# A change to a kernel

A Trainium2 kernel in Tile for eight cores. Each change is traced through the code before it is run; then its result is given, and at the end why.

## The inputs

From the reference program:

~~~python
D_MODEL = 1024
BATCH = 1
SEQ = 256
DEPTH = 2
GRID_W = 64
CTX_LEN = 256
N_BRANCH = 4
WA = 256
CONF_K = 31
NA_HEADS = 4
NA_HEAD_DIM = 64
WB = NA_HEADS * NA_HEAD_DIM
NA_WIN_ROWS = 8
NA_WIN_COLS = 16
ATTN_SCALE = NA_HEAD_DIM ** -0.5
WC = 256
SC_K = 3
WD = 256
HY_ORDER = 2
HY_SHORT_K = 3
HY_PE_BANDS = 16
HY_PE_DIM = 1 + 2 * HY_PE_BANDS
HY_FILT_HID = 64
HY_FAST_DECAY = 0.3
HY_SLOW_DECAY = 1.5
HY_DECAY_TARGET = 1e-2
D_FF = 2816
N_MOD = 9
LN_EPS = 1e-5
ALPHA = (2 * DEPTH) ** 0.25
BETA = (8 * DEPTH) ** -0.25
OFF_A = 0
OFF_Q = OFF_A + 2 * WA
OFF_K = OFF_Q + WB
OFF_V = OFF_K + WB
OFF_SB = OFF_V + WB
OFF_SC = OFF_SB + WC
OFF_SX = OFF_SC + WC
OFF_HV = OFF_SX + WC
OFF_G = OFF_HV + (1 + HY_ORDER) * WD
P_IN = OFF_G + N_BRANCH * D_MODEL
kernel_name = 'hybrid_conv_na_hyena_diffusion_block'
~~~

## The kernel

This version passes the check below. Parts that the changes do not touch are left out, as marked.

~~~python
import math
import ml_dtypes
import numpy as np
import concourse.bass as bass
from concourse import mybir
from concourse.dve_ops import TENSOR_ADD_SAT
BF = mybir.dt.bfloat16
F32 = mybir.dt.float32
I32 = mybir.dt.int32
ALU = mybir.AluOpType
ACTF = mybir.ActivationFunctionType
AX = mybir.AxisListType
G = [list(range(8))]
ALL = ("core_a", "core_b", "hbm")
D = 1024
# ... lines 16 to 38 left out
def _consts():
# ... lines 40 to 42 left out
    P = np.cos(ang)
    Q = -np.sin(ang)
    alt = (-1.0) ** t
    Qn = Q.copy()
    Qn[:, 0] = alt
    fc = np.concatenate([P, Qn], 1).reshape(2, 128, 4, 128).transpose(1, 0, 2, 3)
    Px = P[:, :128].copy()
    Px[:, 0] = alt
    Qx = Q[:, :128].copy()
# ... lines 52 to 55 left out
    icp = (w[:, None] * P.T) / 512
    icq = (2 * Q.T) / 512
# ... lines 58 to 91 left out
def kernel(tc, ins, outs):
    nc = tc.nc
    C = {k: nc.inline_tensor(v, name="cst_" + k) for k, v in _consts().items()}
# ... lines 95 to 97 left out
    V, A, T, P = nc.vector, nc.scalar, nc.tensor, nc.gpsimd
    flow = {"n": 0, "q": [], "after": None}
    def depend(inst, on):
        tc.add_manual_dep(inst.ins, on.ins.name, mybir.DependencyInfo(mybir.DependencyClass.Sync, mybir.DependencyReason.DATA), reason="pacing")
# ... lines 102 to 114 left out
    with es:
        wp = es.enter_context(tc.sbuf_pool(name="wp", bufs=1))
        kp = es.enter_context(tc.sbuf_pool(name="kp", bufs=1))
        wk = es.enter_context(tc.sbuf_pool(name="wk", bufs=1))
        pm = es.enter_context(tc.psum_pool(name="pm", bufs=5))
        pq = es.enter_context(tc.psum_pool(name="pq", bufs=3))
        def mm_tile(name):
            return pm.tile([128, 512], F32, name=name, tag="mm")
        def sm_tile(name):
            return pq.tile([128, 512], F32, name=name, tag="sm")
        def dbg(name, ap, shape, dt):
            if DBG is not None:
# ... lines 127 to 133 stand in the diff
        dma(out=cst[0:8, :], in_=ins["c"][0, :].rearrange("(k p) -> k p", p=128))
        dma(out=cst[8:16, :], in_=ins["c_ctx"][:].rearrange("(k p) -> k p", p=128))
        ident = kp.tile([128, 128], BF, name="ident")
        dma(out=ident[:], in_=C["ident"][:, :])
        epsr = kp.tile([2, 128], BF, name="epsr")
        A.dma_start(out=epsr[:], in_=C["eps"][:, :])
        wma, wmb, SA, SB = {}, {}, {}, {}
        win, wo2, wA, wD, wC, wv, wg, wcf = {}, {}, {}, {}, {}, {}, {}, {}
# ... lines 142 to 158 left out
        def load_params(l, part=2):
            b_in = ins["b_in"]
            pdma, pp = (P.dma_start, pid_p) if l == 0 else (dma, pid)
            if part != 1:
# ... lines 163 to 174 left out
            if part == 0:
# ... lines 176 to 194 left out
        def load_ffn(l, i):
            t = wp.tile([128, 8, 2, HID], BF, name=f"win{l}{i}", tag="win", bufs=2)
# ... lines 197 to 201 left out
        def load_wo2(l, i):
            o = wp.tile([128, 3, D], BF, name=f"wo2{l}{i}", tag="wo2", bufs=2)
# ... lines 204 to 207 left out
        def load_mix(l):
# ... lines 209 to 226 left out
            wg[l] = wp.tile([128, 8, 4, 128], BF, name=f"wg{l}", tag="wg")
# ... lines 228 to 236 left out
            wout[l] = wp.tile([128, D], BF, name=f"wout{l}", tag="wout")
# ... lines 238 to 250 left out
        P.memset(onesf[:], 1.0)
        onerow = kp.tile([1, 128], BF, name="onerow")
        P.memset(onerow[:], 1.0)
# ... lines 254 to 256 left out
        def load_filt(l):
            pdma, pp = (P.dma_start, pid_p) if l == 0 else (dma, pid)
            if l == 0:
                pdma(out=zt[:], in_=C["z"][:, :])
                pdma(out=dec[:].rearrange("p a b c -> p (a b c)"),
                    in_=C["dec"][:, :, :, :, :].rearrange("p r a b c -> p r (a b c)")[:, bass.ds(pp, 1), :].rearrange("p r f -> p (r f)"))
# ... lines 263 to 285 left out
        def alltoall(dst, src, stream, pat):
            with tc.collective(replica_groups=G, shared_outs=[dst], sems=1, stream=stream) as cc:
                (r,) = cc.sems
                inc = cc.remote_dma_broadcast_einops(dst, src, remote_sem=r, rearrange=pat)
                cc.wait_inc(r, inc, acquire=[dst])
            return cc.last_trigger
        PA, PB = {}, {}
        PM = {}
        def prep_bmod(l):
            PM[l] = kp.tile([128, 16], F32, name=f"PM{l}")
            ps = pq.tile([128, 1024], BF, name="psp", tag="sm")
            T.transpose(ps[:, 0:16], SM[l][:], ident[0:16, 0:16])
            V.tensor_copy(out=PM[l][:], in_=ps[:, 0:16])
        def prep_pa(l):
            PA[l] = kp.tile([128, 128], F32, name=f"PA{l}")
            ps = pq.tile([128, 1024], BF, name="psp", tag="sm")
            T.transpose(ps[:, 0:128], SA[l][:], ident[:])
            V.tensor_copy(out=PA[l][:], in_=ps[:, 0:128])
        def prep_pb(l):
            PB[l] = kp.tile([128, 32], F32, name=f"PB{l}")
            ps = pq.tile([128, 1024], BF, name="psp", tag="sm")
            T.transpose(ps[:, 128:160], SB[l][:], ident[0:32, 0:32])
            V.tensor_copy(out=PB[l][:], in_=ps[:, 128:160])
        xf = {}
        ps = pq.tile([128, 1024], BF, name="psx", tag="sm")
        for k in range(8):
            T.transpose(ps[:, 64 * k : 64 * k + 64], xrow[:, 128 * k : 128 * k + 128], ident[0:64, 0:64])
        T.transpose(ps[:, 512:528], cst[:], ident[0:16, 0:16])
        for s in range(2):
            xf[s] = wk.tile([128, 8, 32], F32, name=f"x0{s}", tag=f"xn{s}")
# ... lines 316 to 323 left out
        mods, trig = {}, {}
        def mod_part(l, which):
            wt, nt, c0 = (wma[l], 2, 0) if which == 0 else (wmb[l], 7, 2)
            ps = sm_tile("psmod")
            for t in range(nt):
                for k in range(8):
                    T.matmul(ps[:, 2 * t : 2 * t + 2], lhsT=wt[:, k, 128 * t : 128 * t + 128], rhs=sv[:, k, :], start=(k == 0), stop=(k == 7))
            own = kp.tile([128, nt, 2], F32, name=f"mown{l}{which}")
            V.tensor_tensor(out=own[:], in0=ps[:, 0 : 2 * nt].rearrange("p (t s) -> p t s", s=2),
                            in1=PM[l][:, c0 : c0 + nt].unsqueeze(2).to_broadcast([128, nt, 2]), op=ALU.add)
            full = kp.tile([128, 8, nt * 2], F32, name=f"mall{l}{which}")
            trig["mod", l, which] = gather(full[:], own[:].rearrange("p t s -> p (t s)"), "m", "R p f -> S p R f")
            return full
        derived = {}
        def prep_mod_a(l):
            mods[l, 0] = mod_part(l, 0)
            derive_a(l)
        def derive_a(l):
            m = mods[l, 0][:].rearrange("p r (j s) -> p (r j) s", s=2)
            sc = kp.tile([128, 8, 2], F32, name=f"sc0{l}")
            V.tensor_scalar(out=sc[:], in0=m[:, 8:16, :], scalar1=1.0, scalar2=None, op0=ALU.add)
            for s in range(2):
                derived[l, "sh0", s] = m[:, 0:8, s]
                derived[l, "sc0", s] = sc[:, :, s]
        def prep_mod_b(l):
            mods[l, 1] = mod_part(l, 1)
            derive_b(l)
        def derive_b(l):
            m = mods[l, 1][:].rearrange("p r (j s) -> p (r j) s", s=2)
            q = kp.tile([128, 6, 8, 2], F32, name=f"scb{l}")
            for i, (mi, mul, add) in enumerate([(2, 0.25, 0.0), (4, 1.0, 1.0), (5, 0.5, 0.0), (7, 1.0, 1.0), (8, 0.25, 0.0)]):
                V.tensor_scalar(out=q[:, i], in0=m[:, (mi - 2) * 8 : (mi - 2) * 8 + 8, :], scalar1=mul, scalar2=add, op0=ALU.mult, op1=ALU.add)
            V.tensor_tensor(out=q[:, 5], in0=m[:, 24:32, :], in1=PA[l][:, 48:56].unsqueeze(2).to_broadcast([128, 8, 2]), op=ALU.mult)
            for s in range(2):
                derived[l, "g2", s] = q[:, 0, :, s]
                derived[l, "sc1", s] = q[:, 1, :, s]
                derived[l, "sh1", s] = m[:, 8:16, s]
                derived[l, "g5", s] = q[:, 2, :, s]
                derived[l, "sc2", s] = q[:, 3, :, s]
                derived[l, "sh2", s] = m[:, 32:40, s]
                derived[l, "g8", s] = q[:, 4, :, s]
                derived[l, "bo5", s] = q[:, 5, :, s]
# ... lines 366 to 407 left out
        def modulate_gather(s, xn, sc, sh, dst):
            m, r = stats(xn, ones1, 8, s)
            h = wk.tile([128, 8, 32], BF, name="h", tag=f"h{s}")
            li = affine(h[:], xn, m, r, sc, sh, s)
            tg = gather(dst, h[:].rearrange("p k t -> p (k t)"), f"s{s}", "R p f -> S p R f")
            return tg
        def residual(s, xn, bo=None):
            xs = wk.tile([128, 8, 32], F32, name="xs", tag=f"xs{s}")
            if bo is None:
                A.activation(out=xs[:], in_=xn, func=ACTF.Copy, scale=ALPHA)
            else:
# ... lines 419 to 427 stand in the diff
            y = wk.tile([128, 8, 32], F32, name="y", tag=f"y{s}")
            V.tensor_tensor(out=y[:], in0=ps[:, 0:256].rearrange("p (k t) -> p k t", k=8), in1=xs[s][:], op=ALU.add)
            yield
            m, r = stats(y[:], ones1, 8, s)
            x = wk.tile([128, 8, 32], F32, name="xn", tag=f"xn{s}")
            affine(x[:], y[:], m, r, PA[l][:, 8 * i : 8 * i + 8], PA[l][:, 24 + 8 * i : 32 + 8 * i], s)
            xn[s] = x
            yield
            if nxt is not None:
                l2, key, dst, bo = nxt
                modulate_gather(s, x[:], derived[l2, "sc" + key, s], derived[l2, "sh" + key, s], dst())
                xs[s] = residual(s, x[:], derived[l2, "bo5", s] if bo else None)
                yield
        def ffn_tile(s):
            return wk.tile([128, 8, 8, 32], BF, name="hF", tag=f"hF{s}", bufs=1)
        last = {}
        def out_proj(s, kts, gate, pool=None):
            prt = wk.tile([128, 8, 8, 32], BF, name="part", tag=f"part{s}", bufs=1)
            for m2 in range(4):
# ... lines 447 to 450 left out
                        T.matmul(po[:, 256 * mi : 256 * mi + 256], lhsT=lh[:, 128 * m : 128 * m + 128], rhs=rh, start=(j == 0), stop=(j == len(kts) - 1))
                for mi in range(2):
                    m = 2 * m2 + mi
                    src = po[:, 256 * mi : 256 * mi + 256].rearrange("p (r t) -> p r t", r=8)
                    if mi == 0:
                        last["a"] = A.activation(out=prt[:, :, m, :], in_=src, func=ACTF.Copy, scale=gate[:, m : m + 1])
# ... lines 457 to 466 stand in the diff
                V.tensor_copy(out=g[:], in_=derived[l, key, s])
                gates_c[l, key, s] = g
            return gates_c[l, key, s]
        def ffn_hid(s, l, i):
            hT = hF[s]
            hid = wk.tile([128, 3, 256], BF, name="hid", tag=f"hid{s}")
            hids[s] = hid
            for j, (o, m) in enumerate(KT):
# ... lines 475 to 479 left out
                th = wk.tile([128, 256], F32, name="th", tag="th", bufs=2)
                ia = A.activation(out=th[0:m], in_=pg[0:m, 256:512], func=ACTF.Tanh, scale=0.5)
                V.scalar_tensor_tensor(out=th[0:m], in0=th[0:m], scalar=1.0, in1=pg[0:m, 256:512], op0=ALU.add, op1=ALU.mult)
                iv = V.tensor_tensor(out=hid[0:m, j], in0=th[0:m], in1=pg[0:m, 0:256], op=ALU.mult)
                fill(ia, iv, 7)
                yield
        def ffn_out(s, l, i, key):
            hid = hids[s]
            yield from out_proj(s, [(wo2[l, i][0:m, j], hid[0:m, j]) for j, (o, m) in enumerate(KT)], gate_cols(l, key, s))
        def ffn(s, l, i, key):
            yield from ffn_hid(s, l, i)
            yield from ffn_out(s, l, i, key)
        def run(order, **gens):
            for c in order:
                if c in gens:
                    next(gens[c], None)
        def drain(*gens):
            for g in gens:
                for _ in g:
                    pass
        KPP, KQQ, dg3, dgc, Bt = {}, {}, {}, {}, {}
        def rr_sin(out, arg, tmp):
            V.tensor_scalar(out=tmp, in0=arg, scalar1=1.0 / (2 * math.pi), scalar2=12582912.0, op0=ALU.mult, op1=ALU.add)
            V.tensor_scalar(out=tmp, in0=tmp, scalar1=-12582912.0, scalar2=None, op0=ALU.add)
            V.scalar_tensor_tensor(out=arg, in0=tmp, scalar=-2 * math.pi, in1=arg, op0=ALU.mult, op1=ALU.add)
# ... lines 505 to 518 stand in the diff
            return wf
        def filt_h(l, i, wf, hp):
            h = wk.tile([64, 256], F32, name="fh", tag=f"fh{i}", bufs=1)
            tmp = wk.tile([64, 256], F32, name="ft", tag="fh2", bufs=1)
            ps = sm_tile("psh")
            if i == 0:
                T.matmul(ps[0:64, 0:256], lhsT=wf[0:33, 0, 0:64], rhs=zt[:], start=True, stop=True)
            else:
                T.matmul(ps[0:64, 0:256], lhsT=wf[:, 1, 0:64], rhs=hp[:], start=True, stop=True)
            ar = wk.tile([64, 256], F32, name="fa", tag="fh3", bufs=1)
# ... lines 529 to 531 left out
        def filt_k(l, wf, h):
            hk = wk.tile([128, 2, 2, 64], F32, name="hk", tag="fh2", bufs=1)
            for tt in range(2):
                ps = sm_tile("psk")
                T.matmul(ps[:, 0:128], lhsT=h[:, 128 * tt : 128 * tt + 128], rhs=wf[:, 2, :], start=True, stop=True)
# ... lines 537 to 539 left out
            yield
            sq = wk.tile([128, 2, 128], F32, name="fsq", tag="fh3", bufs=1)
# ... lines 542 to 545 left out
            yield
            nr = wk.tile([128, 128], F32, name="nr", tag="nr", bufs=1)
# ... lines 548 to 551 left out
            sd = wk.tile([128, 2, 2, 64], BF, name="sd", tag="sd", bufs=1)
            tm = wk.tile([128, 64], F32, name="ftm", tag="ftm", bufs=1)
# ... lines 554 to 566 left out
            yield
# ... lines 568 to 577 left out
        def d3_(l):
            d3 = kp.tile([128, 3, 128], BF, name=f"d3{l}")
            dg3[l] = d3
            for j in range(3):
                V.tensor_scalar(out=d3[:, j], in0=ident[:], scalar1=PB[l][:, 17 + j : 18 + j], scalar2=None, op0=ALU.mult)
        def diags(l):
            dc = kp.tile([128, 31, 2, 128], BF, name="dc", tag="dc")
            dgc[l] = dc
            for j in range(31):
                c = 56 + 2 * j
                fa.append((dc[:, j, 0], PA[l][:, c : c + 1]))
                fp.append((dc[:, j, 1], PA[l][:, c + 1 : c + 2]))
        fa, fp = [], []
        def fill_a(n):
            for _ in range(min(n, len(fa))):
                o, c = fa.pop(0)
                A.activation(out=o, in_=ident[:], func=ACTF.Copy, scale=c)
        def fill_p(n):
            for _ in range(min(n, len(fp))):
                o, c = fp.pop(0)
                P.tensor_tensor(out=o, in0=ident[:], in1=c.to_broadcast([128, 128]), op=ALU.mult)
        def fill(ia, iv, n):
            if fa:
                with tc.issue_after(ia.ins), tc.issue_after(iv.ins):
                    fill_a(n)
                    fill_p(n)
        def attn_bias(l):
            b = kp.tile([128, 4, 64], BF, name=f"bt{l}")
            Bt[l] = b
            half = pv % 2
            for ql in range(2):
                sl = slice(64 * ql, 64 * ql + 64)
                V.tensor_tensor(out=b[sl], in0=rp[l][sl, bass.ds(3 - ql - 2 * half, 4), :],
                                in1=msk[sl, 0, :].unsqueeze(1).to_broadcast([64, 4, 64]), op=ALU.mult)
            V.tensor_tensor(out=b[:], in0=b[:], in1=msk[:, 1, :].unsqueeze(1).to_broadcast([128, 4, 64]), op=ALU.add)
        hM = {}
        for s in range(2):
            hM[s] = kp.tile([128, 10, 8, 32], BF, name=f"hM{s}")
            P.memset(hM[s][:, 0], 0.0)
            P.memset(hM[s][:, 9], 0.0)
        c3 = {}
        for s in range(2):
            c3[s] = kp.tile([128, 258], BF, name=f"c3{s}")
            P.memset(c3[s][:], 0.0)
# ... lines 622 to 631 left out
        def kv(s, l):
            pk = mm_tile("pk")
            psC, psD = pk[:, 0:256], pk[:, 256:512]
            proj(psC, wC[l], s)
            proj(psD, wD[l], s)
            kT[s] = wk.tile([64, 256], BF, name="kT", tag=f"kT{s}")
            V.tensor_scalar(out=kT[s][:], in0=psC[64:128], scalar1=PB[l][64:128, 15:16], scalar2=None, op0=ALU.add)
            vD = wk.tile([128, 256], BF, name="vD", tag="vD")
            A.activation(out=vD[:], in_=psD, func=ACTF.Copy)
            transp_v(s, vD)
            yield
        def mixer(s, l):
            br = wk.tile([128, 256], BF, name="br", tag=f"br{s}", bufs=1)
            P.memset(br[64:128, 128:256], 0.0)
            half = pv % 2
            nk = 512 if s == 0 else 256
            hw = wk.tile([128, 8, 96], BF, name="hw", tag="Phw")
# ... lines 649 to 655 stand in the diff
            proj(psA, wA[l], s)
            for mt in range(4):
                for k in range(8):
                    T.matmul(psc[:, 64 * mt : 64 * mt + 62], lhsT=wcf[l][:, k, 128 * mt : 128 * mt + 128], rhs=hw[:, k, 17:79], start=(k == 0), stop=(k == 7))
# ... lines 660 to 666 stand in the diff
            V.scalar_tensor_tensor(out=u[:], in0=tg[:], scalar=1.0, in1=ua[:], op0=ALU.add, op1=ALU.mult)
            yield
            proj(psD, wD[l], s)
            proj(psC, wC[l], s)
            scx = wk.tile([128, 256], BF, name="scx", tag="scx", bufs=1)
            V.tensor_scalar(out=scx[96:128], in0=psD[96:128], scalar1=PB[l][96:128, 14:15], scalar2=None, op0=ALU.add)
# ... lines 673 to 679 stand in the diff
            kT[s] = wk.tile([64, 256], BF, name="kT", tag=f"kT{s}")
            V.tensor_scalar(out=kT[s][:], in0=psC[64:128], scalar1=PB[l][64:128, 15:16], scalar2=None, op0=ALU.add)
            transp_v(s, vD)
            yield
            pq1 = sm_tile("pq1")
            pt, pf = pq1[:, 0:128], pq1[:, 256:512]
            for tt in range(2):
# ... lines 687 to 700 stand in the diff
            def spectrum(z, o):
                pU = sm_tile("pU")
                for q in range(4):
                    for tt in range(2):
# ... lines 705 to 711 stand in the diff
                V.tensor_tensor(out=t2[:, 2:4], in0=U[:, 0:2], in1=KQQ[l][:, o, 1], op=ALU.mult)
                V.tensor_tensor(out=Y[:], in0=t1[:], in1=t2[:], op=ALU.add)
                return Y
            Y = spectrum(z0, 0)
            yield
            psv = sm_tile("pscv")
# ... lines 718 to 724 stand in the diff
            def gate_mm(b):
                if b % 2 == 0:
                    pgs[0] = mm_tile("pgt")
                pg = pgs[0][:, 256 * (b % 2) : 256 * (b % 2) + 256]
                proj(pg, wg[l][:, :, b, :], s)
                t = wk.tile([128, 256], BF, name=f"gt{b}", tag=f"gt{b}{s}", bufs=1)
                A.activation(out=t[:], in_=pg, func=ACTF.Tanh, scale=0.5, bias=hgb[:, b : b + 1])
                tgs.append(t)
            gate_mm(0)
            py = sm_tile("py")
# ... lines 735 to 741 stand in the diff
            b2 = lambda ap: ap.unsqueeze(1).to_broadcast([128, 2, 32])
            b3 = lambda ap: ap.unsqueeze(2).to_broadcast([128, 2, 32])
            V.tensor_tensor(out=cv[:], in0=cv[:], in1=b2(cm), op=ALU.subtract)
            V.scalar_tensor_tensor(out=cv[:], in0=cv[:], scalar=0.5, in1=b3(PA[l][:, 120:122]), op0=ALU.mult, op1=ALU.mult)
            V.tensor_tensor(out=cv[:], in0=cv[:], in1=b2(cr), op=ALU.mult)
            V.scalar_tensor_tensor(out=cv[:], in0=b3(PA[l][:, 122:124]), scalar=0.5, in1=cv[:], op0=ALU.mult, op1=ALU.add)
            ct_ = wk.tile([128, 2, 32], F32, name="ct_", tag="ct_")
            A.activation(out=ct_[:], in_=cv[:], func=ACTF.Tanh)
            co = wk.tile([128, 2, 32], BF, name="co", tag=f"co{s}")
            V.scalar_tensor_tensor(out=co[:], in0=ct_[:], scalar=1.0, in1=cv[:], op0=ALU.add, op1=ALU.mult)
            call = wk.tile([128, 8, 2, 32], BF, name="call", tag=f"call{s}", bufs=1)
            gather(call[:].rearrange("p r a t -> p r (a t)"), co[:].rearrange("p a t -> p (a t)"), f"c{s}", "R p f -> S p R f")
            yield
            pS = mm_tile("pS")
            if s == 0:
                T.matmul(pS[:, 0:256], lhsT=qT[:], rhs=kT[0][:], start=True, stop=False)
                T.matmul(pS[:, 0:256], lhsT=flip[:], rhs=Bt[l][:].rearrange("p a b -> p (a b)"), start=False, stop=True)
                T.matmul(pS[:, 256:512], lhsT=qT[:], rhs=kT[1][:], start=True, stop=True)
            else:
                T.matmul(pS[:, 0:256], lhsT=qT[:], rhs=kT[1][:], start=True, stop=True)
# ... lines 762 to 768 stand in the diff
            yield
# ... lines 770 to 783 stand in the diff
            for q in range(n4):
                T.matmul(pO[64:128, 256:384], lhsT=vs[q], rhs=PT[:, q], start=(q == 0), stop=(q == n4 - 1))
            A.activation(out=br[64:128, 0:128], in_=pO[64:128, 256:384], func=ACTF.Identity, bias=PB[l][64:128, 20:21])
            yield
            for q in range(4):
                T.matmul(pO[0:32, 0:256], lhsT=Y[:, q], rhs=ic[:, q, :], start=(q == 0), stop=(q == 3))
            V.tensor_tensor(out=br[0:32, :], in0=x2[:], in1=pO[0:32, 0:256], op=ALU.mult)
            ball = wk.tile([128, 8, 256], BF, name="ball", tag=f"rcb{s}", bufs=1)
            gather(ball[:], br[:], f"s{s}", "R p f -> S p R f")
            yield
            gate_mm(3)
            yield
# ... lines 796 to 801 left out
            def comb(b, y):
                a = wk.tile([128, 256], BF, name=f"gb{b}", tag=f"gb{b}{s}", bufs=1)
# ... lines 804 to 809 left out
            yield
# ... lines 811 to 819 left out
            yield
            yield from out_proj(s, [(wout[l][:], mg[:])], gate_cols(l, "g5", s))
        ET = mybir.EngineType
        with tc.manual_schedule(engines={ET.PE, ET.Activation, ET.DVE}):
            prep_bmod(0)
            for s in (0, 1):
                hF[s] = ffn_tile(s)
                xs[s] = residual(s, xf[s][:])
            mods[0, 0] = mod_part(0, 0)
            flow["n"] = 4
            load_mod_b(0)
            prep_pa(0)
            diags(0)
            with tc.issue_after(trig["mod", 0, 0].ins):
# ... lines 834 to 837 left out
                yy[s] = wk.tile([128, 2, 8, 32], BF, name="yy8", tag=f"yy8{s}")
                V.tensor_copy(out=yy[s][:, 0], in_=xf[s][:])
                A.activation(out=yy[s][:, 1], in_=xf[s][:], func=ACTF.Square)
            for s in (0, 1):
                a, b = 32 * s, 64 + 32 * s
                for k in range(8):
                    T.matmul(ps[:, a : a + 32], lhsT=ones1[0][:], rhs=yy[s][:, 0, k, :], start=(k == 0), stop=(k == 7))
# ... lines 845 to 851 stand in the diff
            fill_a(31)
            xc = {}
            v2 = wk.tile([128, 64], F32, name="v2", tag="ua")
            V.custom_op(TENSOR_ADD_SAT, out=v2[:], in0=ps[:, 64:128], in1=ms2[:], s0=-EPS, s1=-3.0e38)
            for s in (0, 1):
                xc[s] = wk.tile([128, 8, 32], F32, name="n", tag=f"n{s}")
            V.tensor_tensor(out=xc[0][:], in0=xf[0][:], in1=bm(st2[:, 0]), op=ALU.subtract)
# ... lines 859 to 861 left out
            derive_a(0)
            for s in (0, 1):
# ... lines 864 to 866 left out
                trig[s] = gather(hF[s][:].rearrange("p r k t -> p r (k t)"), h[:].rearrange("p k t -> p (k t)"), f"s{s}", "R p f -> S p R f")
                if s == 0:
                    V.tensor_tensor(out=xc[1][:], in0=xc[1][:], in1=bm(st2[:, 3]), op=ALU.mult)
            with tc.issue_after(trig[1].ins):
# ... lines 871 to 873 left out
            H0, H1 = ffn_hid(0, 0, 0), ffn_hid(1, 0, 0)
            run("H", H=H0)
            mods[0, 1] = mod_part(0, 1)
            with tc.issue_after(trig["mod", 0, 1].ins):
                load_filt(0)
                fill_p(12)
            run("hhHH", h=H0, H=H1)
            flow["after"] = trig["mod", 0, 1]
            fc = kp.tile([128, 2, 4, 128], BF, name="fc")
            dma(out=fc[:], in_=C["fc"][:, :, :, :])
            fx = kp.tile([128, 2, 2, 128], BF, name="fx")
            dma(out=fx[:], in_=C["fx"][:, :, :, :])
            ic = kp.tile([128, 4, 256], BF, name="ic")
            dma(out=ic[:], in_=C["ic"][:, :, :])
            flip = kp.tile([128, 128], BF, name="flip")
            dma(out=flip[:], in_=C["flip"][:, :])
            msk = kp.tile([128, 2, 64], BF, name="msk")
            dma(out=msk[:], in_=C["mask"][:, :, :])
            em = kp.tile([128, 62], BF, name="em")
            dma(out=em[:], in_=C["em"][:, :, :][:, bass.ds(pid, 1), :].rearrange("p r f -> p (r f)"))
# ... lines 894 to 904 left out
            load_ffn(1, 1)
            flow["n"] = 0
            derive_b(0)
            drain(ffn_out(0, 0, 0, "g2"))
        hmv = lambda s: hM[s][:, 1:9].rearrange("p r k t -> p r (k t)")
        def new_hF(s):
# ... lines 911 to 990 stand in the diff
            for k in range(8):
                T.transpose(po[:, k], xb[:, k], ident[:])
            xo = wk.tile([32, D], BF, name="xo", tag="rcb1")
            V.tensor_copy(out=xo[:], in_=po[:].rearrange("p k c -> p (k c)"))
            for hh, tg in ((0, "wcf"), (1, "wg")):
                xall = wp.tile([32, 8, 512], BF, name=f"xall{hh}", tag=tg)
                gather(xall[:], xo[:, 512 * hh : 512 * hh + 512], f"s{hh}", "R p f -> S p R f")
                dma(out=outs[0][0, :, 512 * hh : 512 * hh + 512].rearrange("(r p) f -> p r f", p=32), in_=xall[:])
~~~

## The check

Each version is built for the chip and then run in the instruction-level simulator with its race detector on. The run must end, and the outputs must be finite and agree with the reference within bounds. A version can fail by a data race, a semaphore race, a deadlock, NaN or inf, wrong values, a read of memory that it has not written, or a refusal by the build. The simulator fills memory that was never written with NaN and refuses most reads of bytes that still belong to an earlier tile. Tile gives a tile its slot at its first write; tiles of one tag take their slots in the order in which the code first writes them, while other ready work may be reordered; a deadlock over slots is found when the kernel is built.

## Change 1, to the kernel above

~~~diff
--- before.py
+++ after.py
@@ -127,7 +127,7 @@
                 d = nc.dram_tensor("dbg_" + name, shape, dt)
                 dma(out=d[tuple(slice(None) for _ in shape)], in_=ap)
                 DBG[name] = d
-        xrow = kp.tile([64, D], BF, name="xrow")
+        xrow = wk.tile([64, D], BF, name="xrow", tag="part0")
         dma(out=xrow[0:32, :], in_=ins["x"][0, :, :])
         dma(out=xrow[32:64, :], in_=ins["ctx"][0, :, :])
         cst = kp.tile([16, 128], BF, name="cst")
@@ -419,9 +419,7 @@
                 V.scalar_tensor_tensor(out=xs[:], in0=xn, scalar=ALPHA, in1=bt(bo), op0=ALU.mult, op1=ALU.add)
             return xs
         def post(s, l, i, nxt=None):
-            rc = wk.tile([128, 8, 256], BF, name="rc", tag=f"rcb{s}", bufs=1)
-            alltoall(rc[:], part[s], f"s{s}", "R p S f -> S p R f")
-            yield
+            rc = rcs[s]
             ps = sm_tile("pssum")
             for r in range(8):
                 T.matmul(ps[:, 0:256], lhsT=ident[:], rhs=rc[:, r, :], start=(r == 0), stop=(r == 7))
@@ -457,10 +455,11 @@
                     else:
                         last["v"] = V.tensor_scalar(out=prt[:, :, m, :], in0=src, scalar1=gate[:, m : m + 1], scalar2=None, op0=ALU.mult)
                 if m2 == 3:
-                    part[s] = prt[:].rearrange("p r m t -> p r (m t)")
+                    rcs[s] = wk.tile([128, 8, 256], BF, name="rc", tag=f"rcb{s}", bufs=1)
+                    alltoall(rcs[s][:], prt[:].rearrange("p r m t -> p r (m t)"), f"s{s}", "R p S f -> S p R f")
                 yield
         gates_c, hids = {}, {}
-        hF, xs, xn, part = {}, {}, {}, {}
+        hF, xs, xn, rcs = {}, {}, {}, {}
         def gate_cols(l, key, s):
             if (l, key, s) not in gates_c:
                 g = kp.tile([128, 8], F32, name=f"gc{l}{key}{s}")
@@ -505,14 +504,15 @@
             V.tensor_scalar(out=arg, in0=arg, scalar1=3.1415925, scalar2=-3.1415925, op0=ALU.min, op1=ALU.max)
             A.activation(out=out, in_=arg, func=ACTF.Sin)
         def filters(l):
-            wf = filt_w(l)
+            with tc.issue_after(last["v"].ins):
+                wf = filt_w(l)
             h = None
             for i in range(2):
                 h = filt_h(l, i, wf, h)
                 yield
             yield from filt_k(l, wf, h)
         def filt_w(l):
-            wf = kp.tile([64, 3, 128], F32, name=f"wf{l}")
+            wf = wk.tile([64, 3, 128], F32, name=f"wf{l}", tag="wf")
             V.tensor_copy(out=wf[0:33, 0, 0:64], in_=w1b[l][0:33, 0, :])
             V.tensor_copy(out=wf[:, 1, 0:64], in_=w1b[l][:, 1, :])
             V.tensor_copy(out=wf[:, 2, :], in_=w3b[l][:].rearrange("k q c -> k (q c)"))
@@ -649,7 +649,7 @@
             V.tensor_copy(out=hw[:].rearrange("p k (r t) -> p r k t", r=3), in_=hM[s][:, bass.ds(pv, 3), :, :])
             hb = wk.tile([128, 2], F32, name="hb", tag="hb")
             V.tensor_scalar(out=hb[:], in0=PA[l][:, 126:128], scalar1=0.5, scalar2=None, op0=ALU.mult)
-            hgb = wk.tile([128, 4], F32, name="hgb", tag="hgb")
+            hgb = wk.tile([128, 4], F32, name="hgb", tag=f"hgb{s}")
             V.tensor_scalar(out=hgb[:], in0=PB[l][:, 9:13], scalar1=0.5, scalar2=None, op0=ALU.mult)
             pA, pC = mm_tile("pA"), mm_tile("pC")
             psA, psD, psC, psc = pA[:, 0:256], pA[:, 256:512], pC[:, 0:256], pC[:, 256:512]
@@ -660,7 +660,7 @@
             A.activation(out=c3[s][0:96, 1:257], in_=psA[0:96], func=ACTF.Identity, bias=PB[l][0:96, 13:14])
             tg = wk.tile([128, 2, 62], F32, name="tg", tag="tg", bufs=1)
             ua = wk.tile([128, 2, 62], F32, name="ua", tag="ua")
-            u = wk.tile([128, 2, 62], BF, name="u", tag="u")
+            u = wk.tile([128, 2, 62], BF, name="u", tag=f"u{s}")
             for ct in range(2):
                 A.activation(out=tg[:, ct], in_=psc[:, 64 * (2 + ct) : 64 * (2 + ct) + 62], func=ACTF.Tanh, scale=0.5, bias=hb[:, ct : ct + 1])
                 V.scalar_tensor_tensor(out=ua[:, ct], in0=psc[:, 64 * ct : 64 * ct + 62], scalar=PA[l][:, 124 + ct : 125 + ct], in1=em[:], op0=ALU.add, op1=ALU.mult)
@@ -673,7 +673,7 @@
             V.scalar_tensor_tensor(out=c3[s][96:128, 1:257], in0=psA[96:128], scalar=PB[l][96:128, 13:14], in1=scx[96:128], op0=ALU.add, op1=ALU.mult)
             vD = wk.tile([128, 256], BF, name="vD", tag="vD")
             A.activation(out=vD[:], in_=psD, func=ACTF.Copy)
-            scb = wk.tile([128, 256], BF, name="scb", tag="scb", bufs=1)
+            scb = wk.tile([128, 256], BF, name="scb", tag=f"scb{s}", bufs=1)
             A.activation(out=scb[32:64], in_=psD[32:64], func=ACTF.Identity, bias=PB[l][32:64, 14:15])
             qT = wk.tile([64, 128], BF, name="qT", tag=f"qT{s}")
             V.tensor_scalar(out=qT[:], in0=pC[0:64, bass.ds(half * 128, 128)], scalar1=PB[l][0:64, 15:16], scalar2=0.125, op0=ALU.add, op1=ALU.mult)
@@ -687,14 +687,14 @@
                 for j in range(3):
                     T.matmul(pt[:, 64 * tt : 64 * tt + 64], lhsT=c3[s][:, 128 * tt + j : 128 * tt + j + 128], rhs=dg3[l][:, j, 0:64], start=(j == 0), stop=False)
                 T.matmul(pt[:, 64 * tt : 64 * tt + 64], lhsT=onerow[:], rhs=srow[l][:], start=False, stop=True)
-            z0 = wk.tile([128, 2, 32], BF, name="z0", tag="z0")
-            x1 = wk.tile([128, 2, 32], F32, name="x1", tag="x1")
+            z0 = wk.tile([128, 2, 32], BF, name="z0", tag=f"z0{s}")
+            x1 = wk.tile([128, 2, 32], F32, name="x1", tag=f"x1{s}")
             ptv = pt.rearrange("p (a i c) -> p a i c", a=2, i=2)
             V.tensor_copy(out=z0[:], in_=ptv[:, :, 0])
             V.tensor_copy(out=x1[:], in_=ptv[:, :, 1])
             for j in range(3):
                 T.matmul(pf[0:64], lhsT=dg3[l][:, j, 64:128], rhs=c3[s][:, j : j + 256], start=(j == 0), stop=(j == 2))
-            x2 = wk.tile([32, 256], BF, name="x2", tag="x2", bufs=1)
+            x2 = wk.tile([32, 256], BF, name="x2", tag=f"x2{s}", bufs=1)
             V.tensor_scalar(out=x2[:], in0=pf[0:32], scalar1=PB[l][64:96, 16:17], scalar2=None, op0=ALU.add)
             V.tensor_tensor(out=br[32:64, :], in0=scb[32:64], in1=pf[32:64], op=ALU.mult)
             yield
@@ -705,7 +705,7 @@
                         T.matmul(pU[:, 32 * q : 32 * q + 32], lhsT=fc[:, tt, q, :], rhs=z[:, tt], start=(tt == 0), stop=(tt == 1))
                 t1 = wk.tile([128, 4, 32], F32, name="t1", tag="t1")
                 t2 = wk.tile([128, 4, 32], F32, name="t2", tag="t2")
-                Y = wk.tile([128, 4, 32], BF, name="Y", tag="Y")
+                Y = wk.tile([128, 4, 32], BF, name="Y", tag=f"Y{s}")
                 U = pU[:, 0:128].rearrange("p (q c) -> p q c", q=4)
                 V.tensor_tensor(out=t1[:], in0=U, in1=KPP[l][:, o].rearrange("p a b c -> p (a b) c"), op=ALU.mult)
                 V.tensor_tensor(out=t2[:, 0:2], in0=U[:, 2:4], in1=KQQ[l][:, o, 0], op=ALU.mult)
@@ -718,7 +718,7 @@
             for ct in range(2):
                 for j in range(31):
                     T.matmul(psv[:, 32 * ct : 32 * ct + 32], lhsT=dgc[l][:, j, ct], rhs=u[:, ct, j : j + 32], start=(j == 0), stop=(j == 30))
-            cv = wk.tile([128, 2, 32], F32, name="cv", tag="cv")
+            cv = wk.tile([128, 2, 32], F32, name="cv", tag=f"cv{s}")
             V.tensor_tensor(out=cv[:], in0=psv[:, 0:64].rearrange("p (a b) -> p a b", a=2), in1=PA[l][:, 118:120].unsqueeze(2).to_broadcast([128, 2, 32]), op=ALU.add)
             yield
             pgs, tgs = {}, []
@@ -735,7 +735,7 @@
             for tt in range(2):
                 for q in range(4):
                     T.matmul(py[:, 32 * tt : 32 * tt + 32], lhsT=ic[:, q, 128 * tt : 128 * tt + 128], rhs=Y[:, q], start=(q == 0), stop=(q == 3))
-            z1 = wk.tile([128, 2, 32], BF, name="z1", tag="z1")
+            z1 = wk.tile([128, 2, 32], BF, name="z1", tag=f"z1{s}")
             V.tensor_tensor(out=z1[:], in0=x1[:], in1=py[:, 0:64].rearrange("p (a c) -> p a c", a=2), op=ALU.mult)
             yield
             cm, cr = stats(cv[:], ones4, 2, s)
@@ -762,7 +762,7 @@
             mx = wk.tile([128, 4], F32, name="mx", tag=f"mx{s}")
             V.reduce_max(mx[:, 0:1], pS[:, 0:nk], axis=AX.X)
             V.tensor_scalar(out=mx[:, 1:2], in0=mx[:, 0:1], scalar1=-1.0, scalar2=None, op0=ALU.mult)
-            Pm = wk.tile([128, 512], BF, name="Pm", tag="Pm", bufs=1)
+            Pm = wk.tile([128, 512], BF, name="Pm", tag=f"Pm{s}", bufs=1)
             A.activation(out=Pm[:, 0:nk], in_=pS[:, 0:nk], func=ACTF.Exp, bias=mx[:, 1:2], accum_out=mx[:, 2:3])
             V.reciprocal(mx[:, 3:4], mx[:, 2:3])
             V.tensor_scalar(out=Pm[:, 0:nk], in0=Pm[:, 0:nk], scalar1=mx[:, 3:4], scalar2=None, op0=ALU.mult)
@@ -770,14 +770,13 @@
             gate_mm(1)
             Y = spectrum(z1, 1)
             yield
+            gate_mm(2)
             pT = pm.tile([128, 4, 128], BF, name="pT", tag="mm")
             n4 = nk // 128
             for q in range(n4):
                 T.transpose(pT[:, q], Pm[:, 128 * q : 128 * q + 128], ident[:])
             PT = wk.tile([128, 4, 128], BF, name="PT", tag="PT", bufs=1)
             V.tensor_copy(out=PT[:, 0:n4], in_=pT[:, 0:n4])
-            yield
-            gate_mm(2)
             pO = sm_tile("pO")
             vv = [vT[t][:].rearrange("p a b c -> p a (b c)") for t in ((0, 1) if s == 0 else (1,))]
             vs = [v_[:, tt] for v_ in vv for tt in range(2)]
@@ -845,7 +844,7 @@
                 T.matmul(ps[:, b : b + 32], lhsT=epsr[:], rhs=two1[:], start=True, stop=False)
                 for k in range(8):
                     T.matmul(ps[:, b : b + 32], lhsT=ones1[1][:], rhs=yy[s][:, 1, k, :], start=False, stop=(k == 7))
-            ms2 = wk.tile([128, 64], F32, name="ms2", tag="x1")
+            ms2 = wk.tile([128, 64], F32, name="ms2", tag="x10")
             A.activation(out=ms2[:], in_=ps[:, 0:64], func=ACTF.Square)
             st2 = wk.tile([128, 4, 32], F32, name="st2", tag="t1")
             V.tensor_copy(out=st2[:, 0:2], in_=ps[:, 0:64].rearrange("p (a b) -> p a b", a=2))
@@ -911,80 +910,60 @@
             hF[s] = ffn_tile(s)
             return hF[s][:].rearrange("p r k t -> p r (k t)")
         with tc.manual_schedule(engines={ET.PE}):
-            P0 = post(0, 0, 0, (0, "1", lambda: hmv(0), True))
-            next(P0)
-            run("H", H=H1)
-            prep_pb(0)
-            d3_(0)
-            F0 = filters(0)
-            O1 = ffn_out(1, 0, 0, "g2")
-            run("OFPOFOP", P=P0, O=O1, F=F0)
-            drain(O1, H1)
-            P1 = post(1, 0, 0, (0, "1", lambda: hmv(1), True))
-            next(P1)
-            with tc.issue_after(last["v"].ins):
-                attn_bias(0)
-            run("FPFQFQ", P=P0, Q=P1, F=F0)
-            drain(P0)
-            m, M = mixer(0, 0), mixer(1, 0)
-            run("mFmmQmm", m=m, Q=P1, F=F0)
-            drain(F0)
-            drain(P1)
-            run("MmMmmm", m=m, M=M)
-            run("mmMmMmmM", m=m, M=M)
-            run("mMmmmmmmm", m=m, M=M)
-            drain(m)
-            P0 = post(0, 0, 1, (0, "2", lambda: new_hF(0), False))
-            next(P0)
-            run("MMMPMMPMMMP", M=M, P=P0)
-            prep_pa(1)
-            prep_pb(1)
-            d3_(1)
-            prep_bmod(1)
-            drain(P0)
-            L0 = ffn(0, 0, 1, "g8")
-            run("MMMLMMMMM", M=M, L=L0)
-            drain(M)
-            P1 = post(1, 0, 1, (0, "2", lambda: new_hF(1), False))
-            next(P1)
-            run("LLQLQLLL", L=L0, Q=P1)
-            drain(L0)
-            P0 = post(0, 0, 2, (1, "0", lambda: new_hF(0), False))
-            next(P0)
-            mods[1, 0] = mod_part(1, 0)
-            mods[1, 1] = mod_part(1, 1)
-            diags(1)
-            derive_a(1)
-            derive_b(1)
-            run("QPP", P=P0, Q=P1)
-            drain(P1)
-            C1 = ffn(1, 0, 1, "g8")
-            run("CCCP", P=P0, C=C1)
-            drain(C1, P0)
-            P1 = post(1, 0, 2, (1, "0", lambda: new_hF(1), False))
-            next(P1)
-            L0 = ffn(0, 1, 0, "g2")
-            F1 = filters(1)
-            run("LQLFLQLLQLL", L=L0, Q=P1, F=F1)
-            drain(L0)
-            P0 = post(0, 1, 0, (1, "1", lambda: hmv(0), True))
-            next(P0)
-            drain(P1)
-            C1 = ffn(1, 1, 0, "g2")
-            run("CPCPCFCCCCFPFFF", P=P0, C=C1, F=F1)
-            drain(C1, P0, F1)
-            P1 = post(1, 1, 0, (1, "1", lambda: hmv(1), False))
-            next(P1)
-            while fa:
-                fill(last["a"], last["v"], 7)
-            with tc.issue_after(last["v"].ins):
-                attn_bias(1)
-            m = mixer(0, 1)
-            run("mQmmQmmQ", m=m, Q=P1)
-            drain(P1, kv(1, 1), m)
-            P0 = post(0, 1, 1, (1, "2", lambda: new_hF(0), False))
-            drain(P0, ffn(0, 1, 1, "g8"))
-            drain(post(0, 1, 2))
+            def lat():
+                yield from post(0, 0, 0, (0, "1", lambda: hmv(0), True))
+                yield from mixer(0, 0)
+                yield from post(0, 0, 1, (0, "2", lambda: new_hF(0), False))
+                yield from ffn(0, 0, 1, "g8")
+                yield from post(0, 0, 2, (1, "0", lambda: new_hF(0), False))
+                yield from ffn(0, 1, 0, "g2")
+                yield from post(0, 1, 0, (1, "1", lambda: hmv(0), True))
+                yield from mixer(0, 1)
+                yield from post(0, 1, 1, (1, "2", lambda: new_hF(0), False))
+                yield from ffn(0, 1, 1, "g8")
+                yield from post(0, 1, 2)
+            def context():
+                yield from H1
+                yield from ffn_out(1, 0, 0, "g2")
+                yield from post(1, 0, 0, (0, "1", lambda: hmv(1), True))
+                yield from mixer(1, 0)
+                yield from post(1, 0, 1, (0, "2", lambda: new_hF(1), False))
+                yield from ffn(1, 0, 1, "g8")
+                yield from post(1, 0, 2, (1, "0", lambda: new_hF(1), False))
+                yield from ffn(1, 1, 0, "g2")
+                yield from post(1, 1, 0, (1, "1", lambda: hmv(1), False))
+                yield from kv(1, 1)
+            def side():
+                prep_pb(0)
+                d3_(0)
+                yield from filters(0)
+                with tc.issue_after(last["v"].ins):
+                    attn_bias(0)
+                yield
+                with tc.issue_after(last["v"].ins):
+                    prep_pa(1)
+                    prep_pb(1)
+                    d3_(1)
+                    prep_bmod(1)
+                yield
+                mods[1, 0] = mod_part(1, 0)
+                mods[1, 1] = mod_part(1, 1)
+                diags(1)
+                yield
+                derive_a(1)
+                derive_b(1)
+                yield from filters(1)
+                with tc.issue_after(last["v"].ins):
+                    attn_bias(1)
+                yield
+            L, S, C = lat(), side(), context()
+            for part in (
+                "CSCLCCLCSLSCSCLCLSLSLLLLCCCCCLCCCLCLCLCCLSCLCLCLCLCLCLLCLCLS",
+                "CSLLLCCCLLCLCLCCSLSLCSCLSCSLLLCCCLLCLCLCCLLCCLCLLCLLLLLLLLLL",
+                "LLLLLLLLLLLLLLLLLL",
+            ):
+                run(part, L=L, S=S, C=C)
+            drain(S, C, L)
             xb = wk.tile([128, 8, 32], BF, name="xb", tag="h1")
             V.tensor_copy(out=xb[:], in_=xn[0][:])
             po = pm.tile([32, 8, 128], BF, name="pfin", tag="mm")
~~~

### Trace

1. Hunks in the diff's order.
- `xrow` leaves `kp` for `wk`, tag `part0`.
- `post` drops its tile, `alltoall` and first `yield`, and reads `rcs[s]`.
- `out_proj` allocates `rc` (tag `rcb{s}`) and starts the `alltoall` at `m2 == 3`; dict `part` becomes `rcs`.
- `filters` puts `filt_w` under `issue_after(last["v"].ins)`; `wf` moves to `wk`, tag `wf`.
- Mixer tags gain `{s}`: `hgb`, `u`, `scb`, `z0`, `x1`, `x2`, `Y`, `cv`, `z1`, `Pm`.
- `gate_mm(2)` moves ahead of `pT`, and one `yield` goes.
- `ms2` takes tag `x10`.
- The second PE schedule becomes generators `lat`, `context` and `side`, driven by three strings; the `while fa` loop goes.

2. `xrow` is 2048 B per partition and `prt` `[128, 8, 8, 32]` BF is 4096 B, so the slot is large enough. The two DMAs write rows 0:32 and 32:64. The `psx` transposes read all 64 rows before `ffn_out(0, 0, 0)` writes the first `prt`. That write waits for the transposes, and they do not depend on it. Closed.

3. Is `rcs[s]` filled before `post` reads it? `drain(ffn_out(0, 0, 0, "g2"))` sets `rcs[0]` before `lat` starts. In each generator, `ffn` or `mixer` ends with `out_proj` and `post` follows. `rcb{s}` is also `ball`, which the merge before `out_proj` consumes in the same stream, so `rc` takes the slot after `ball`. `rc` is then consumed by the eight identity matmuls of the next `post`. `xo` on `rcb1` comes after the last `rc` of stream 1. `prt` stays a live operand of the collective, so its slot cannot be refilled first. Closed.

4. Step counts. `post` has 3 yields with `nxt` and 2 without; `ffn_hid` has 3 (352 columns per core over tiles of at most 128) and `ffn_out` 4. `mixer` is m1 to m14 plus 4 of `out_proj`, so 18. `H1` has run twice, so C1 is its third tile. C2–C5 are `ffn_out`, C6–C8 `post`, C9–C26 `mixer(1, 0)`. L1–L3 are `post`, L4–L21 `mixer(0, 0)`. `filters` has 5 yields, and its tail falls in S6 with `attn_bias(0)`.

5. First string expanded: C1 S1 C2 L1 C3 C4 L2 C5 S2 L3 S3 C6 S4 C7 L4 C8 L5 S5 L6 S6 L7–L10 C9–C13 L11 C14–C16 L12 C17 L13 C18 L14 C19 C20 L15 S7 C21 L16 C22 L17 C23 L18 C24 L19 C25 L20 C26 L21 L22 C27 L23 C28 L24 S8.
- `PB[0]` and `dg3[0]` come in S1, before L4.
- `KPP[0]` is complete by S6, before the first `spectrum` at L7.
- `kT[1]` and `vT[1]` come at C10, before L11 (m8) uses `kT[1]` and L13 uses `vT[1]`.
- `Bt[0]` comes at S6.
All names exist before use.

6. Can PE's fixed order deadlock over a single slot? Values crossing a yield while the other mixer runs are `hgb` m1–m12, `u` m1–m5, `scb` m2–m3, `x1` m3–m6, `x2` m3–m11, `Y` m4–m6 and m9–m11, `cv` m5–m7, `Pm` m8–m10. L9 (m6) precedes C9, yet L's `x2` and `hgb` stay live to L14 and L15 while C11 writes `x2`. A shared `x2` would block there; the new `x2{s}` splits it. The remaining shared tags are `Phw`, `hb`, `tg`, `ua`, `scx`, `vD`, `t1`, `t2`, `ct_` and `PT`. Each is written and last read inside one step. `PT` is so because the merge put its copy and its `pO` reads in m10.

7. PSUM: five `mm` and three `sm` slots. `pgt` lives from m6 to m9. After L9 one is held; C9 adds `pA` and `pC`, three in all, released after C10. L11 adds `pS`; C14 adds its own `pgt`; C16 another `pS`. L12 and C17 release both `pgt`. L13 holds a second `pgt` plus a short-lived `pT`, and C18 the same, at most four. `pO` (`sm`) spans m10–m11 in both streams, two of three slots, and L14 and C19 release them in turn. No cycle in the printed tiles.

8. `gate_mm(2)` before `pT`: it reads `wg[l]` and `hgb`, both ready, and its `Tanh` writes `gt2{s}`. `pT`, the `PT` copy, then `pO` follow in PE order. The PE transposes keep BF in and BF out with unit-step 128-wide runs. Closed.

9. The tags `x10` and `x11` clash with no printed tag (`xn{s}`, `xs{s}`, `x2{s}`); `ms2` and `x1` are both 256 B. The reads of `ms2` end in the first block.

10. Second string: C29 S9 L25–27 C30–32 L28 L29 C33 L30 C34 L31 C35 C36 S10 L32 S11 L33 C37 S12 C38 L34 S13 C39 S14 L35–37 C40–42 L38 L39 C43 L40 C44 L41 C45 C46 L42 L43 C47 C48 L44 C49 L45 L46 C50 L47–L56. L34 needs `derived[1, "sc0"]`, set at S9. C50 is `kv(1, 1)`, before L52 (m8). The third string carries L57–L74, and `drain(S, C, L)` finishes the generators before `xn[0]` is read.

11. Does removing `while fa` leave `dc` partly written? S8 appends 31 entries to `fa` and to `fp`. Each `ffn_hid` step fills 7: L25, L26, L27 and C30 make 28, C31 takes the last 3. The read is at L49 (m5). An `fp` leftover from layer 0 would depend on left-out `fill_p` calls; the old loop popped on the same `if fa` rule, so the count is equal. The slot's earlier readers, L8 and C13, precede S8.

12. `wf` with one slot: `wf0` is last read by the `psk` matmuls at S3, `wf1` is written at S9. The `issue_after` edges point to a DVE instruction traced earlier, so they add no backward edge in the code's order. All of `wf` that is read is written: `wf[0:33, 0]`, `[:, 1, 0:64]`, `[:, 2]`.

13. PE waits on loads: the S7 transposes of `SA[1]` and `SB[1]` precede the `wout[0]` reads at C23. The old order also had `prep_pa(1)` before the context `out_proj`, so a load stuck behind `wout[1]` would have stopped that too. S8 before C30 likewise matches the old `mod_part` before the context FFN. S9 is new: `filters(1)` now precedes L25 and C30, where the old one followed the context FFN. It needs `w1b[1]` and `w3b[1]`, whose load lines are left out.

14. The tail of the mixer is the other place that rests on left-out lines: the tag of `mg` (811–819). C22 and L17 both make it, and C23–C26 alternate with L18–L21, so one shared slot would be a PE cycle. The neighbouring `gt{b}{s}`, `gb{b}{s}`, `call{s}` and `part{s}` are all per stream, but `mg` itself cannot be read.

15. Space: the added tiles are 16+248+512+128+256+512+256+256+128+1024 = 3336 B. The savings are 2048 (`xrow`) plus 1536 (one `wf` of two), 3584 B. The total does not grow.

16. Weighing: no fault follows from the printed lines. The riskiest new access is the late context `x2` write at C11 while L's is live until L14, closed by `tag=f"x2{s}"`. The residual risk is a slot deadlock in the left-out merge lines or loads. The forecast is that it passes.

Verdict before the run: it passes the check (chance of passing: 73 in 100).

### Result

The version passed the check.

## Why change 1 passed

A near version deadlocked:

~~~text
concourse.bass_interp.DeadlockException: Deadlock detected!
Tile br_3343 (needed by I-3344, InstMemset from kernel.py::645) is waiting for a slot of tag 'br0' of pool 'wk' (bufs=1); all of that tag's slots are held by br_1107.
Tile hgb_1479 (needed by I-1480, InstTensorScalarPtr from kernel.py::653) is waiting for a slot of tag 'hgb' (without tag= or offset=, a tile's tag is its name) of pool 'wk' (bufs=1); all of that tag's slots are held by hgb_1113.
Tile x2_1580 (needed by I-1581, InstTensorScalarPtr from kernel.py::698) is waiting for a slot of tag 'x2' (without tag= or offset=, a tile's tag is its name) of pool 'wk' (bufs=1); all of that tag's slots are held by x2_1308.
[cut]
~~~

From that version to this one (the hunks that bear on the fault; 3 others are left out):

~~~diff
--- before.py
+++ after.py
@@ -650,5 +650,5 @@
             hb = wk.tile([128, 2], F32, name="hb", tag="hb")
             V.tensor_scalar(out=hb[:], in0=PA[l][:, 126:128], scalar1=0.5, scalar2=None, op0=ALU.mult)
-            hgb = wk.tile([128, 4], F32, name="hgb", tag="hgb")
+            hgb = wk.tile([128, 4], F32, name="hgb", tag=f"hgb{s}")
             V.tensor_scalar(out=hgb[:], in0=PB[l][:, 9:13], scalar1=0.5, scalar2=None, op0=ALU.mult)
             pA, pC = mm_tile("pA"), mm_tile("pC")
@@ -661,5 +661,5 @@
             tg = wk.tile([128, 2, 62], F32, name="tg", tag="tg", bufs=1)
             ua = wk.tile([128, 2, 62], F32, name="ua", tag="ua")
-            u = wk.tile([128, 2, 62], BF, name="u", tag="u")
+            u = wk.tile([128, 2, 62], BF, name="u", tag=f"u{s}")
             for ct in range(2):
                 A.activation(out=tg[:, ct], in_=psc[:, 64 * (2 + ct) : 64 * (2 + ct) + 62], func=ACTF.Tanh, scale=0.5, bias=hb[:, ct : ct + 1])
@@ -674,5 +674,5 @@
             vD = wk.tile([128, 256], BF, name="vD", tag="vD")
             A.activation(out=vD[:], in_=psD, func=ACTF.Copy)
-            scb = wk.tile([128, 256], BF, name="scb", tag="scb", bufs=1)
+            scb = wk.tile([128, 256], BF, name="scb", tag=f"scb{s}", bufs=1)
             A.activation(out=scb[32:64], in_=psD[32:64], func=ACTF.Identity, bias=PB[l][32:64, 14:15])
             qT = wk.tile([64, 128], BF, name="qT", tag=f"qT{s}")
@@ -688,6 +688,6 @@
                     T.matmul(pt[:, 64 * tt : 64 * tt + 64], lhsT=c3[s][:, 128 * tt + j : 128 * tt + j + 128], rhs=dg3[l][:, j, 0:64], start=(j == 0), stop=False)
                 T.matmul(pt[:, 64 * tt : 64 * tt + 64], lhsT=onerow[:], rhs=srow[l][:], start=False, stop=True)
-            z0 = wk.tile([128, 2, 32], BF, name="z0", tag="z0")
-            x1 = wk.tile([128, 2, 32], F32, name="x1", tag="x1")
+            z0 = wk.tile([128, 2, 32], BF, name="z0", tag=f"z0{s}")
+            x1 = wk.tile([128, 2, 32], F32, name="x1", tag=f"x1{s}")
             ptv = pt.rearrange("p (a i c) -> p a i c", a=2, i=2)
             V.tensor_copy(out=z0[:], in_=ptv[:, :, 0])
@@ -695,5 +695,5 @@
             for j in range(3):
                 T.matmul(pf[0:64], lhsT=dg3[l][:, j, 64:128], rhs=c3[s][:, j : j + 256], start=(j == 0), stop=(j == 2))
-            x2 = wk.tile([32, 256], BF, name="x2", tag="x2", bufs=1)
+            x2 = wk.tile([32, 256], BF, name="x2", tag=f"x2{s}", bufs=1)
             V.tensor_scalar(out=x2[:], in0=pf[0:32], scalar1=PB[l][64:96, 16:17], scalar2=None, op0=ALU.add)
             V.tensor_tensor(out=br[32:64, :], in0=scb[32:64], in1=pf[32:64], op=ALU.mult)
@@ -706,5 +706,5 @@
                 t1 = wk.tile([128, 4, 32], F32, name="t1", tag="t1")
                 t2 = wk.tile([128, 4, 32], F32, name="t2", tag="t2")
-                Y = wk.tile([128, 4, 32], BF, name="Y", tag="Y")
+                Y = wk.tile([128, 4, 32], BF, name="Y", tag=f"Y{s}")
                 U = pU[:, 0:128].rearrange("p (q c) -> p q c", q=4)
                 V.tensor_tensor(out=t1[:], in0=U, in1=KPP[l][:, o].rearrange("p a b c -> p (a b) c"), op=ALU.mult)
@@ -719,5 +719,5 @@
                 for j in range(31):
                     T.matmul(psv[:, 32 * ct : 32 * ct + 32], lhsT=dgc[l][:, j, ct], rhs=u[:, ct, j : j + 32], start=(j == 0), stop=(j == 30))
-            cv = wk.tile([128, 2, 32], F32, name="cv", tag="cv")
+            cv = wk.tile([128, 2, 32], F32, name="cv", tag=f"cv{s}")
             V.tensor_tensor(out=cv[:], in0=psv[:, 0:64].rearrange("p (a b) -> p a b", a=2), in1=PA[l][:, 118:120].unsqueeze(2).to_broadcast([128, 2, 32]), op=ALU.add)
             yield
@@ -736,5 +736,5 @@
                 for q in range(4):
                     T.matmul(py[:, 32 * tt : 32 * tt + 32], lhsT=ic[:, q, 128 * tt : 128 * tt + 128], rhs=Y[:, q], start=(q == 0), stop=(q == 3))
-            z1 = wk.tile([128, 2, 32], BF, name="z1", tag="z1")
+            z1 = wk.tile([128, 2, 32], BF, name="z1", tag=f"z1{s}")
             V.tensor_tensor(out=z1[:], in0=x1[:], in1=py[:, 0:64].rearrange("p (a c) -> p a c", a=2), op=ALU.mult)
             yield
@@ -763,5 +763,5 @@
             V.reduce_max(mx[:, 0:1], pS[:, 0:nk], axis=AX.X)
             V.tensor_scalar(out=mx[:, 1:2], in0=mx[:, 0:1], scalar1=-1.0, scalar2=None, op0=ALU.mult)
-            Pm = wk.tile([128, 512], BF, name="Pm", tag="Pm", bufs=1)
+            Pm = wk.tile([128, 512], BF, name="Pm", tag=f"Pm{s}", bufs=1)
             A.activation(out=Pm[:, 0:nk], in_=pS[:, 0:nk], func=ACTF.Exp, bias=mx[:, 1:2], accum_out=mx[:, 2:3])
             V.reciprocal(mx[:, 3:4], mx[:, 2:3])
@@ -771,4 +771,5 @@
             Y = spectrum(z1, 1)
             yield
+            gate_mm(2)
             pT = pm.tile([128, 4, 128], BF, name="pT", tag="mm")
             n4 = nk // 128
@@ -777,6 +778,4 @@
             PT = wk.tile([128, 4, 128], BF, name="PT", tag="PT", bufs=1)
             V.tensor_copy(out=PT[:, 0:n4], in_=pT[:, 0:n4])
-            yield
-            gate_mm(2)
             pO = sm_tile("pO")
             vv = [vT[t][:].rearrange("p a b c -> p a (b c)") for t in ((0, 1) if s == 0 else (1,))]
~~~

The change interleaves `mixer(0, 0)` and `mixer(1, 0)` anew on a PE order that `manual_schedule(engines={ET.PE})` fixes, so the easiest break was a single-slot tile of one stream staying live while the other stream needs the same tag. In the first string `mixer(0, 0)` is seven steps in when `mixer(1, 0)` starts; its `hgb` is still read by `gate_mm(3)` and its `x2` by the `br[0:32, :]` product.

The near version also interleaved the mixers, with shared tags, and its message names this: `hgb_1479` waits for a slot "held by hgb_1113", `x2_1580` for one "held by x2_1308". In the printed first string, by this version's steps, the holders' last readers are fed by PE matmuls at L14 and L15, behind matmuls of the waiting stream, and PE stops once one of those needs what the unwritten tile holds up. The deciding rule is that a tile gets its slot at its first write, which the check states, and waits while an earlier tile holds that slot, which the message shows.

Here `tag=f"hgb{s}"` and `tag=f"x2{s}"` give each stream its own slot, as do the other renamed tags. `gate_mm(2)` moved up and the dropped `yield` put the write and last read of the still shared `PT` in one step. The `br0` line likely follows from the same block, since that tag is already per stream. The earlier schedule also overlapped the mixers, but with strings fitted to the shared slots: there the context `hgb` write stood before the latent `gate_mm(3)`, but its first reader, the context `gate_mm(0)`, stood after it.

On a chip. No chip run of this version is shown, and a pass in the simulator leaves that open.

The trace in hindsight. The forecast was right. Step 6 decided it: it listed most of the values that cross a `yield` and closed them with the per-stream tags.

One false step. Step 6's list of the values that cross a `yield` omits `z0` (m3–m4) and `z1` (m6–m9). The latent `z1` is live from L9 to L12, while C14 writes the context one, so a shared `z1` slot would have made that write wait. The diff gives both tags `{s}`, so the verdict is not affected. The ranges that step 6 does give stand, and step 15's sum of 3336 is right.

Steps 4, 11, 13 and 14 rested on left-out lines; the pass settles `mg`, the load order and the `dc` fills for this build.

To carry over. When two generators that share single-slot tags are interleaved anew under a fixed PE order, list every tile that lives across a `yield` and check that no PE instruction ahead of its last reader depends, directly or through a held slot, on the other stream's first write of that tag.
